# A change to a kernel

A Trainium2 kernel in raw Bass. Each change is traced through the code before it is run; then its result is given, and at the end why.

## The inputs

From the reference program:

~~~python
D_MODEL = 1024
BATCH = 1
SEQ = 512
DEPTH = 2
N_MIXERS = 4
HEAD_DIM = 64
ROPE_THETA = 10000.0
NORM_EPS = 1e-6
PLE_DIM = 256
Q_BLOCK = 128
NEG_INF = -1e30
DIFF_HEADS = D_MODEL // (2 * HEAD_DIM)
DIFF_VDIM = 2 * HEAD_DIM
DIFF_IN = 4 * DIFF_HEADS * HEAD_DIM + DIFF_HEADS * DIFF_VDIM
DIFF_OUT = DIFF_HEADS * DIFF_VDIM
DIFF_LAMBDA_STD = 0.1
NSA_HEADS = D_MODEL // HEAD_DIM
NSA_GROUPS = 4
NSA_CMP_LEN = 32
NSA_CMP_STRIDE = 16
NSA_CMP_HIDDEN = 128
NSA_SLC_BLOCK = 64
NSA_TOPN = 16
NSA_N_LOCAL = 2
NSA_WINDOW = 512
NSA_Q_CHUNK = 16
NSA_FORCE_BONUS = 1e4
NSA_IN = NSA_HEADS * HEAD_DIM + 6 * NSA_GROUPS * HEAD_DIM + 3 * NSA_HEADS
NSA_OUT = NSA_HEADS * HEAD_DIM
MOBA_HEADS = D_MODEL // HEAD_DIM
MOBA_BLOCK = 256
MOBA_TOPK = 3
MOBA_Q_CHUNK = 8
MOBA_IN = 3 * MOBA_HEADS * HEAD_DIM
MOBA_OUT = MOBA_HEADS * HEAD_DIM
DIL_PATTERNS = ((128, 1), (512, 4), (2048, 16))
DIL_HEADS = 8
DIL_Q_BLOCK = 64
DIL_IN = len(DIL_PATTERNS) * 3 * DIL_HEADS * HEAD_DIM
~~~

The reference program's inputs, by name, type and shape:

~~~text
x: float32 [1, 512, 1024]
p: float32 [2, 1, 512, 256]
positions: int32 [1, 512]
norm_gains: float32 [2, 4, 1024]
ple_norm_g: float32 [2, 1024]
ple_gate_w: float32 [2, 1024, 1024]
ple_proj_w: float32 [2, 256, 1024]
ffn_w_up: float32 [2, 1024, 5632]
ffn_conv_w: float32 [2, 3, 5632]
ffn_conv_b: float32 [2, 5632]
ffn_w_down: float32 [2, 2816, 1024]
diff_w_in: float32 [1, 1024, 3072]
diff_w_out: float32 [1, 1024, 1024]
diff_lam_q1: float32 [1, 64]
diff_lam_k1: float32 [1, 64]
diff_lam_q2: float32 [1, 64]
diff_lam_k2: float32 [1, 64]
diff_subln_g: float32 [1, 128]
nsa_w_in: float32 [1, 1024, 2608]
nsa_w_out: float32 [1, 1024, 1024]
nsa_ck_pos: float32 [1, 32, 64]
nsa_ck_w1: float32 [1, 32, 64, 128]
nsa_ck_w2: float32 [1, 128, 64]
nsa_cv_pos: float32 [1, 32, 64]
nsa_cv_w1: float32 [1, 32, 64, 128]
nsa_cv_w2: float32 [1, 128, 64]
moba_w_in: float32 [0, 1024, 3072]
moba_w_out: float32 [0, 1024, 1024]
dil_w_in: float32 [0, 1024, 4608]
dil_w_out: float32 [0, 512, 1024]
~~~

## The kernel

This version passes the check below. Parts that the changes do not touch are left out, as marked.

~~~python
from contextlib import ExitStack, contextmanager
import math
import numpy as np
import concourse.bass as bass
import concourse.mybir as mybir
F32 = mybir.dt.float32
F32R = mybir.dt.float32r
BF16 = mybir.dt.bfloat16
I32 = mybir.dt.int32
ALU = mybir.AluOpType
ACT = mybir.ActivationFunctionType
AX = mybir.AxisListType
P = 128
SEQ = 512
D = 1024
TT = SEQ // P
KT = D // P
HEAD = 64
HALF = D // 2
# ... lines 20 to 27 left out
GROUPS = 4
GHEADS = D // HEAD // GROUPS
ORDER = (0, 3, 1, 2)
DEEP = 3
CMP_LEN = 32
CMP_STRIDE = 16
N_CMP = (SEQ - CMP_LEN) // CMP_STRIDE + 1
N_PAD = 32
# ... lines 36 to 41 left out
PARTS = 4
# ... lines 43 to 59 left out
class Chain:
    def __init__(self, engine, sem):
        self.engine, self.sem, self.base, self.n = engine, sem, 0, 0
    def step(self, ins):
        ins.then_inc(self.sem, 1)
        self.n += 1
# ... lines 66 to 68 left out
    def wait(self, last):
        self.engine.wait_ge(self.sem, self.base + self.n - last)
    @contextmanager
    def loop(self, start, end, per):
        before = self.base + self.n
# ... lines 74 to 78 left out
def trunk(nc, x_in, w_in, const_in, gain_in, conv_in, subln_in, lam_in, pos_in, pT_in, w1_in,
          cpos_in, w2_in, out):
    ctx = ExitStack()
    with ctx:
# ... lines 83 to 85 left out
        nT_hi = sb("nT_hi", [P, KT, SEQ], F32R)
        nT_lo = sb("nT_lo", [P, KT, SEQ], F32R)
# ... lines 88 to 90 left out
        cosT = sb("cosT", [P, SEQ])
        sinT = sb("sinT", [P, SEQ])
# ... lines 93 to 107 left out
        y0 = sb("y0", [P, TT, HALF])
        nm = sb("nm", [P, TT, 2])
# ... lines 110 to 114 left out
        cst = sb("cst", [P, 3, TT * GHEADS])
        def overlay(*parts):
            with ExitStack() as on:
                return [sb(*part, on=on) for part in parts]
        const, pos_i, ang, turn, xn0, red, lam_v, lam_p = overlay(
            ("const", [P, C_ALL], F32), ("pos_i", [P, SEQ], I32), ("ang", [P, SEQ], F32),
            ("turn", [P, SEQ], F32), ("xn0", [P, TT, D], F32), ("red", [P, SEQ], F32), ("lam_v", [P, 4, HEAD], F32), ("lam_p", [P, 2, HEAD], F32))
        (V, oT0_hi, oT0_lo, qT0, qT1, kT0, kT1, sh, t1, pr, amix, pT, o_raw, o_nrm, o_sq) = overlay(
            ("V", [P, TT, D], F32), ("oT0_hi", [P, KT, SEQ], F32R), ("oT0_lo", [P, KT, SEQ], F32R),
            ("qT0", [P, SEQ], F32), ("qT1", [P, SEQ], F32), ("kT0", [P, SEQ], F32), ("kT1", [P, SEQ], F32),
            ("sh", [P, SEQ], F32), ("t1", [P, SEQ], F32),
            ("pr", [P, 2, SEQ], F32), ("amix", [P, 2, SEQ], F32), ("pT", [P, 2, SEQ], F32),
            ("o_raw", [P, TT, P], F32), ("o_nrm", [P, TT, P], F32), ("o_sq", [P, TT, P], F32))
        qT, kT = [qT0, qT1], [kT0, kT1]
        hT_hi, hT_lo = overlay(("hT_hi", [P, FT, SEQ], F32R), ("hT_lo", [P, FT, SEQ], F32R))
        room = ("xn", [P, D], F32)
        xn, pe_raw, pe_hi, pe_lo, sg = overlay(
# ... lines 132 to 156 stand in the diff
        A, B = [banks_a[:, n, :] for n in range(4)], [banks_b[:, n, :] for n in range(4)]
        names = """
        x_in0 x_in1 x_in2 x_in3 consts_in gain_in gpost_in conv_in lamv_in pos_in sub_in
        w_in0 w_in1 w_in2 w_in3 w_hi_done w_lo_done units_done tile_done
        consts_ready rope_in rope_tab lam_sum lam_exp lam_ready
        std_done xn_done xT_done nhi_done nlo_done x_updated
        ysq_done y0_done ystd_done xfirst_done v_done
        qrope_done krope_done scores_done negmax_done probs_done mix_done mixT_done ovar_done orinv_done pT_done pv_done
# ... lines 165 to 174 stand in the diff
        S = {n: ctx.enter_context(nc.semaphore(n)) for n in names}
        block = ctx.enter_context(nc.Block())
        def tok(t):
# ... lines 178 to 183 stand in the diff
            if q == 0:
                return ((A[0], A[1]), (A[2], A[3]), (B[0], B[1]), (B[2], B[3]))[t]
            return (B[2], B[3]) if t == TT - 1 else (B[0], B[1])
        def normed(q, t):
            return xn0[:, t, :] if q == 0 else xn[:, :]
        @block.sync
        def _(sp):
# ... lines 191 to 194 left out
            with sp.Fori(1, UNITS // RAW) as i:
                for r in range(RAW):
                    sp.wait_ge(S["w_lo_done"], i * (PARTS * RAW) + PARTS * (r + 1 - RAW))
                    sp.dma_start(w_raw[r][:, :], w_in[bass.ds(i * RAW + r, 1), :, :].rearrange("a p n -> (a p) n"))\
# ... lines 199 to 207 left out
        def _(pool):
            chain = Chain(pool, S["chain_pool"])
            link = chain.link
            for n, c in enumerate((-0.5, 1.5)):
                link(pool.memset(coef[:, n, :], c))
            def low(k, slot, u1, parts=range(PARTS)):
                pool.wait_ge(S["w_hi_done"], u1)
                for part in parts:
                    cols = slice(part * D // PARTS, (part + 1) * D // PARTS)
                    pool.tensor_tensor(w_lo[slot][:, cols], w_raw[k % RAW][:, cols], w_hi[slot][:, cols].bitcast(F32),
                                       ALU.subtract).then_inc(S["w_lo_done"], 1)
# ... lines 219 to 225 left out
            def o_normed(h):
# ... lines 227 to 229 left out
                for n in range(NEWTON):
                    link(pool.tensor_tensor(e, y, y, ALU.mult))
                    link(pool.tensor_tensor(e, e, v, ALU.mult))
                    link(pool.tensor_tensor(e, e, coef[:, 1, :], ALU.add))
                    last = pool.tensor_tensor(y, y, e, ALU.mult)
                    if n < NEWTON - 1:
                        link(last)
                last.then_inc(S["orinv_done"], 1)
# ... lines 238 to 253 left out
            def weigh(g, n):
                m, c, k = sequence[n]
                qt = ORDER[k]
                width = (qt + 1) * P
                pool.wait_ge(S["gstat_done"], 16 * g + n + 1)
                for j in range(2):
                    cols = gp[:, n % DEEP, j, 0:width]
                    gate = gates[:, qt, bass.ds(12 * g + (3 * (2 * m + j) + 1 + c), 1)]
                    pool.tensor_scalar(cols, cols, grec[:, n % 4, j:j + 1], gate, ALU.mult, ALU.mult)\
                        .then_inc(S["gnorm_done"], 1)
# ... lines 264 to 274 left out
        def _(act):
            chain = Chain(act, S["chain_act"])
            link = chain.link
            def signal(ins, name, value):
                ins.then_inc(S[name], 1)
                act.wait_ge(S[name], value)
            def w_high(u, i=0, per=0):
# ... lines 282 to 286 left out
                act.activation(w_hi[u % RING][:, :], w_raw[u % RAW][:, :], ACT.Copy).then_inc(S["w_hi_done"], 1)
# ... lines 288 to 357 left out
            def mlp(layer, name):
                U = PLAN[name]
                def pair(i, p, peeled):
# ... lines 361 to 462 left out
            def exps(h, p, qt):
                for c in range(2):
# ... lines 465 to 469 left out
                    signal(act.activation((scores, pr[:, qt % 2, 0:n])[c], scores, ACT.Exp,
                                          bias=nm[:, qt, c:c + 1],
                                          accum_out=sums[:, p, qt, c:c + 1]),
# ... lines 473 to 490 left out
            def head(h, p, first=False, keys=True, queries=True, i=0, per=0, u=0):
# ... lines 492 to 502 left out
                if not first:
# ... lines 504 to 511 left out
            head(0, 0, first=True, u=UH + 3)
            with chain.loop(0, (DIFF_HEADS - 4) // 2, 2) as i:
# ... lines 514 to 528 left out
            for dst, src in ((w1k[:, :, :], w1_in[0, :, :, :]), (w1v[:, :, :], w1_in[1, :, :, :]), (w2[:, :, :], w2_in),
                             (KR[:, :, GROUPS, :], cpos_in[0, :, :, :]), (VR[:, :, GROUPS, :], cpos_in[1, :, :, :])):
                act.dma_start(dst, src).then_inc(S["cmpw_in"], 16)
            gains(4, None)
            for g in range(GROUPS):
                w_high(PLAN["cmp"] + RING + g)
                for odd in range(2):
                    act.activation(VR[side(odd), :, g, :], by_token(A[g][HEAD:P, :], odd), ACT.Copy)\
                        .then_inc(S["shifted_done"], 1)
            w_high(PLAN["cmp"] + RING + GROUPS)
            act.wait_ge(S["units_done"], PLAN["branch"] + 1)
            signal(act.activation(gT[:, :], B[2], ACT.Sigmoid), "gsig_done", 1)
            act.wait_ge(S["pad_ready"], 1)
            for n, (kv, dst) in enumerate(((1, hid_v), (0, hid_k))):
                act.wait_ge(S["hid_done"], n + 1)
                link(act.activation(cbias[:, kv:kv + 1], A[kv][:, GROUPS * N_CMP:GROUPS * N_CMP + 1], ACT.Copy))
                signal(act.activation(dst[:, :, 0:N_CMP], A[kv][:, 0:GROUPS * N_CMP].rearrange("p (g n) -> p g n", g=GROUPS),
                                      ACT.Gelu_apprx_tanh, bias=cbias[:, kv:kv + 1]), "gelc_done", n + 1)
            act.wait_ge(S["gatesT_done"], 1)
            link(act.activation(gates[:, :, :], A[3].rearrange("p (t n) -> p t n", t=TT)[:, :, 0:3 * D // HEAD],
                                ACT.Copy))
            act.wait_ge(S["kv_done"], 2)
            for m in range(2):
                chain.step(act.activation(kcmp[side(m), :, :], A[2][0:HEAD, 0:P].rearrange("p (g n) -> p g n", g=GROUPS),
                                          ACT.Copy))
# ... lines 554 to 588 stand in the diff
                        signal(act.activation(Q[2 * n + m][side(m), :], B[n][side(m), :], ACT.Copy), "ghi_done",
# ... lines 590 to 596 stand in the diff
                w_high(u + 2, i, per)
                act.wait_ge(S["groupkv_done"], 3 * g + 3)
                for c in range(2):
                    signal(act.activation(Kh[side(c), c, :], B[2][side(c), :], ACT.Copy), "ghi_done", 8 * g + 4 + c + 1)
                for c in range(2):
                    signal(act.activation(Kh[side(1 - c), c, :], Kh[side(c), c, :].bitcast(F32), ACT.Copy), "ghi_done",
                           8 * g + 6 + c + 1)
                act.wait_ge(S["glo_done"], 6 * g + 6)
                for c in range(2):
                    signal(act.activation(Kl[side(1 - c), c, :], Kl[side(c), c, :].bitcast(F32), ACT.Copy), "gkx_done",
# ... lines 607 to 637 stand in the diff
            output_norm(3, 4, "down1", FT, 5)
            embed(1, None, 5)
        @block.vector
        def _(dve):
            chain = Chain(dve, S["chain_dve"])
            link = chain.link
            def signal(ins, name, value):
                ins.then_inc(S[name], 1)
                dve.wait_ge(S[name], value)
            def prepare(q, t):
                if t == 0:
                    dve.wait_ge(S["gain_in"], 16 * (q + 1))
                elif q:
# ... lines 651 to 653 left out
                for half in range(2):
                    cols = slice(HALF * half, HALF * half + HALF)
                    dve.scalar_tensor_tensor(normed(q, t)[:, cols], x[:, t, cols], rinv[:, t:t + 1], g_pre[:, cols],
                                             ALU.mult, ALU.mult).then_inc(S["xn_done"], 1)
            def nT_low(q, t):
                for b, bank in enumerate(xT_banks(q, t)):
                    dve.wait_ge(S["nhi_done"], 8 * q + 2 * t + b + 1)
                    signal(dve.tensor_tensor(nT_lo[:, 4 * b:4 * b + 4, tok(t)],
                                             bank.rearrange("p (k n) -> p k n", k=4),
                                             nT_hi[:, 4 * b:4 * b + 4, tok(t)].bitcast(F32), ALU.subtract),
                           "nlo_done", 8 * q + 2 * t + b + 1)
            def output_norm(r, phase, name, n, q):
                U = PLAN[name]
                dve.wait_ge(S["gpost_in"], 16 * (r + 1))
                for t in range(TT):
                    dve.wait_ge(S["ysq_done"], 4 * r + t + 1)
                    signal(dve.tensor_tensor(y0[:, t, :], B[t], g_post[:, 0:HALF], ALU.mult), "y0_done", 4 * r + t + 1)
                def update(t):
# ... lines 672 to 674 left out
                    dve.scalar_tensor_tensor(x[:, t, 0:HALF], y0[:, t, :], scale, x[:, t, 0:HALF], ALU.mult, ALU.add)\
                        .then_inc(S["xfirst_done"], 1)
                    link(dve.scalar_tensor_tensor(A[t], A[t], scale, g_post[:, HALF:D], ALU.mult, ALU.mult))
                    signal(dve.tensor_tensor(x[:, t, HALF:D], x[:, t, HALF:D], A[t], ALU.add), "x_updated",
# ... lines 679 to 697 left out
            def mlp(layer, name):
                def pair(i, p):
                    j = 2 * i + p
                    def taps(v, dst, bank):
# ... lines 702 to 705 left out
                        last = dve.scalar_tensor_tensor(dst[:, 2:SEQ], bank[:, 0:SEQ - 2], conv[:, bass.ds(4 * f, 1)],
# ... lines 707 to 783 left out
            def maxima(qt, b, scores, negmax, step):
                n = (qt + 1) * P
                dve.wait_ge(S[scores], 2 * step + 2)
# ... lines 787 to 800 left out
            def o_variance(h, p):
# ... lines 802 to 809 left out
                signal(dve.tensor_scalar(y, y, -1.0, float(0x5F3759DF), ALU.mult, ALU.add), "ovar_done", h + 1)
            def oT_low(h):
                dve.wait_ge(S["oThi_done"], h + 1)
                signal(dve.scalar_tensor_tensor(
                    oT0_lo[:, bass.ds(h, 1), :].rearrange("p a n -> p (a n)"), A[2][:, :], subg[:, :],
                    oT0_hi[:, bass.ds(h, 1), :].rearrange("p a n -> p (a n)").bitcast(F32), ALU.mult, ALU.subtract),
# ... lines 816 to 820 left out
            def head(h, p, first=False, keys=True, queries=True):
# ... lines 822 to 825 left out
                if not first:
# ... lines 827 to 833 left out
                if not first:
# ... lines 835 to 840 left out
            head(0, 0, first=True)
            with chain.loop(0, (DIFF_HEADS - 4) // 2, 2 * (12 + 3 + 3 + 5)) as i:
# ... lines 843 to 852 left out
            for g in range(GROUPS):
                dve.wait_ge(S["units_done"], PLAN["cmp"] + g + 1)
                bank = A[g][0:HEAD, :]
                link(dve.tensor_tensor(kt1[:, :], bank, sinT[0:HEAD, :], ALU.mult))
                chain.step(dve.tensor_tensor(bank, bank, cosT[0:HEAD, :], ALU.mult))
                link(dve.stream_shuffle(ksh[:, :], kt1[:, :], [(n + 16) % 32 for n in range(32)]))
                for odd in range(2):
# ... lines 860 to 873 stand in the diff
                U = PLAN["group"]
                flat = "p t h n -> p (t h) n"
                def over_heads(mask):
# ... lines 877 to 886 stand in the diff
                    signal(dve.reciprocal(grec[:, n % 4, :], grec[:, n % 4, :]), "gstat_done", 16 * g + n + 1)
# ... lines 888 to 895 stand in the diff
                            signal(dve.tensor_tensor(Q[2 * n + m][side(1 - m), :], B[n][side(m), :],
                                                     Q[2 * n + m][side(m), :].bitcast(F32), ALU.subtract), "glo_done",
                                   6 * g + 2 * n + m + 1)
                    if n == 1 and first:
                        dve.wait_ge(S["kchi_done"], 1)
                        dve.tensor_tensor(kc[:, :, 1, :], kcmp[:, :, :], kc[:, :, 0, :].bitcast(F32), ALU.subtract)\
                            .then_inc(S["kclo_done"], 1)
                        dve.wait_ge(S["cm_in"], 16)
                        link(dve.tensor_scalar(cm[:, 1, :], cm[:, 0, :], -MASKED, MASKED, ALU.mult, ALU.add))
                for c in range(2):
                    dve.wait_ge(S["ghi_done"], 8 * g + 4 + c + 1)
                    dve.tensor_tensor(Kl[side(c), c, :], B[2][side(c), :], Kh[side(c), c, :].bitcast(F32),
                                      ALU.subtract).then_inc(S["glo_done"], 1)
                dve.wait_ge(S["csc_done"], g + 1)
                for m in range(2):
                    ts_ = slice(2 * m, 2 * m + 2)
                    both = A[m].rearrange("p (t h b n) -> p t h b n", t=2, h=GHEADS, b=2)
                    for b, other in ((1, over_heads(cm[:, 1, :])[:, ts_]), (0, sc[:, ts_, :, :])):
                        link(dve.tensor_tensor(sc[:, ts_, :, :], both[:, :, :, b, :], other, ALU.add))
                link(dve.tensor_reduce(cst[:, 0, :], sc[:, :, :, :].rearrange(flat), AX.X, ALU.max))
                signal(dve.tensor_tensor(sc[:, :, :, :].rearrange(flat), sc[:, :, :, :].rearrange(flat),
                                         cst[:, 0, :].unsqueeze(2).broadcast_to([P, TT * GHEADS, N_PAD]), ALU.subtract),
                       "cexp_in", g + 1)
                gmaxima(0)
                dve.wait_ge(S["cexp_done"], g + 1)
                signal(dve.tensor_tensor(pc[:, :, :, :], pc[:, :, :, :], over_heads(cm[:, 0, :]), ALU.mult),
                       "cm_done", g + 1)
                link(dve.tensor_reduce(cst[:, 1, :], pc[:, :, :, :].rearrange(flat), AX.X, ALU.add))
                link(dve.tensor_scalar(cst[:, 1, :], cst[:, 1, :], 1e-30, None, ALU.max))
                link(dve.reciprocal(cst[:, 2, :], cst[:, 1, :]))
                of_heads = cst[:, 2, :].rearrange("p (t h) -> p t h", t=TT)
                link(dve.tensor_tensor(
                    of_heads, of_heads,
                    gates[:, :, bass.ds(12 * g, 12)].rearrange("p t (h b) -> p t h b", b=3)[:, :, :, 0], ALU.mult))
# ... lines 930 to 951 stand in the diff
            embed(1, None, 5)
        @block.tensor
        def _(pe):
            def weights(u):
                pe.wait_ge(S["w_lo_done"], u * PARTS)
            def transpose(dst, src):
                return pe.matmul(dst, src, ident[:, :], start=True, stop=True, is_transpose=True)
            def transposes(q, t):
                if q and t < TT - 1:
                    pe.wait_ge(S["nlo_done"], 8 * q + 2 * t)
                for b, bank in enumerate(xT_banks(q, t)):
                    pe.wait_ge(S["xn_done"], 8 * q + 2 * t + b + 1)
                    for k in range(4):
                        m = transpose(bank[:, k * P:(k + 1) * P], normed(q, t)[:, (4 * b + k) * P:(4 * b + k + 1) * P])
                    m.then_inc(S["xT_done"], 1)
            def features(bank, slot, rhs_hi, rhs_lo, part=None, cols=slice(0, SEQ), passes=None):
# ... lines 968 to 972 left out
                for k, pas in steps:
                    w = (w_hi, w_hi, w_lo)[pas][slot]
                    r = (rhs_hi, rhs_lo, rhs_hi)[pas]
                    m = pe.matmul(bank[:, cols], w[:, k * P:(k + 1) * P], r[:, k, cols], start=(k, pas) == (0, 0),
                                  stop=(k, pas) == (KT - 1, 2))
                return m
            def tokens(bank, slot, c, lhs_hi, lhs_lo, kk, t, n_k, passes=range(3)):
                for pas in passes:
                    w = (w_hi, w_lo, w_hi)[pas][slot]
                    a = (lhs_hi, lhs_hi, lhs_lo)[pas]
                    m = pe.matmul(bank[:, :], a[:, kk, tok(t)], w[:, c * HALF:(c + 1) * HALF],
# ... lines 984 to 997 left out
            def by_tile(U, units, banks, lhs_hi, lhs_lo, n_k, within, at, free=None):
# ... lines 999 to 1029 left out
            def feature_part(U):
                return lambda n, m, passes: features(A[n], (U + n) % RING, nT_hi, nT_lo,
                                                     cols=slice(256 * m, 256 * m + 256), passes=passes)
# ... lines 1033 to 1103 left out
            def scores(h, p, qt):
# ... lines 1105 to 1107 left out
                for c in range(2):
                    rows = slice(HEAD * c, HEAD * c + HEAD)
# ... lines 1110 to 1172 left out
            head(0, 0, first=True)
# ... lines 1174 to 1190 left out
            features(B[2], U % RING, nT_hi, nT_lo).then_inc(S["units_done"], 1)
            pe.wait_ge(S["shifted_done"], 2 * GROUPS)
            pe.wait_ge(S["cmpw_in"], 80)
            for kv, w1, Z in ((1, w1v, VR), (0, w1k, KR)):
                pe.wait_ge(S["kr_done"], 4 if kv else 2 * GROUPS)
                for m in range(CMP_LEN // 2):
                    at = m // (CMP_STRIDE // 2)
                    ins = pe.matmul(A[kv][:, 0:(GROUPS + 1) * N_CMP], w1[:, m, :],
                                    Z[:, m % (CMP_STRIDE // 2), :, at:at + N_CMP],
                                    start=m == 0, stop=m == CMP_LEN // 2 - 1)
                ins.then_inc(S["hid_done"], 1)
            pe.wait_ge(S["gsig_done"], 1)
            pe.wait_ge(S["pad_ready"], 1)
            for t in range(TT):
                m = transpose(A[3][:, tok(t)], gT[:, tok(t)])
            m.then_inc(S["gatesT_done"], 1)
            def compressed_kv():
                pe.wait_ge(S["gelc_done"], 2)
                pe.matmul(A[2][0:HEAD, 0:P], w2[:, 0, :], hid_k[:, :, :].rearrange("p g n -> p (g n)"), start=True,
                          stop=True).then_inc(S["kv_done"], 1)
                for g in range(GROUPS):
                    m = pe.matmul(A[2][0:N_PAD, P + HEAD * g:P + HEAD * g + HEAD], hid_v[:, g, :], w2[:, 1, :],
                                  start=True, stop=True)
                m.then_inc(S["kv_done"], 1)
            def group(g, first):
# ... lines 1216 to 1225 stand in the diff
                            m = pe.matmul(A[t // 2][:, n * 2 * N_PAD:(n + 1) * 2 * N_PAD], Q[h][:, tok(t)],
                                          kc[:, bass.ds(g, 1), :, :].rearrange("p a b n -> p (a b n)"), start=True,
                                          stop=True)
                    m.then_inc(S["csc_done"], 1)
                def cturn():
                    pe.wait_ge(S["cp_done"], g + 1)
                    for t in range(TT):
                        m = transpose(A[3][:, tok(t)], pc[:, t, :, :].rearrange("p h n -> p (h n)"))
                    m.then_inc(S["cpT_done"], 1)
                def vturn():
                    pe.wait_ge(S["vT_done"], g + 1)
                    for t in range(TT):
# ... lines 1238 to 1247 stand in the diff
                    width = (qt + 1) * P
                    if n == 0:
                        pe.wait_ge(S["ghi_done"], 8 * g + 8)
                        pe.wait_ge(S["gkx_done"], 2 * g + 2)
                    elif n > 1:
                        pe.wait_ge(S["gprobs_done"], 32 * g + 2 * (n - 1))
                    for j in range(2):
                        for K in (Kh, Kl):
                            pe.matmul(B[2 * (n % 2) + j][:, 0:width], Q[2 * m + j][:, tok(qt)], K[:, c, 0:width],
                                      start=K is Kh, stop=False)
# ... lines 1258 to 1284 stand in the diff
                    weights(4 * g + (U + n + 1))
                    features(B[n], (U + n) % RING, nT_hi, nT_lo).then_inc(S["units_done"], 1)
                    if n == 0 and first:
                        compressed_kv()
                    if n == 2:
                        compressed_scores()
                weights(4 * g + (U + 4))
                for part in range(2):
                    features(A[2], (U + 3) % RING, nT_hi, nT_lo, part)
                gscores(0)
                features(A[2], (U + 3) % RING, nT_hi, nT_lo, 2).then_inc(S["units_done"], 1)
# ... lines 1296 to 1311 stand in the diff
                if n == 3:
                    pe.wait_ge(S["goTlo_done"], 2 * GROUPS)
            output(PLAN["out1"], 8, 4, oT1_hi, oT1_lo, KT, 2, last_pairs)
            mlp(1, "up1", 4)
            down(1, "down1", 5, 3)
            embed(1, None, 5)
# ... lines 1318 to 1323 left out
def rotary(w):
    k, n = w.shape
    return w.reshape(k, n // HEAD, 2, 2, 16).transpose(0, 1, 3, 2, 4).reshape(k, n)
def pack(i):
    H = 2 * DIFF_HEADS * HEAD
# ... lines 1329 to 1333 left out
    kv = GROUPS * HEAD
    at = D + kv * np.arange(7)
    part = {n: nw[:, at[j]:at[j + 1]] for j, n in enumerate(("kc", "vc", "ks", "vs", "kw", "vw"))}
    for n in ("kc", "ks", "kw"):
        part[n] = rotary(part[n])
    pair = lambda a, b, g: np.concatenate([part[a][:, g * HEAD:(g + 1) * HEAD], part[b][:, g * HEAD:(g + 1) * HEAD]], 1)
    for layer in range(LAYERS):
        if layer == 1:
            units += [by_features(pair("kc", "vc", g)) for g in range(GROUPS)]
            wide = np.zeros((D, P), np.float32)
            wide[:, :3 * D // HEAD] = nw[:, at[6]:]
            units.append(by_features(wide))
            nq = by_features(rotary(nw[:, :D]))
            for g in range(GROUPS):
                units += [nq[2 * g:2 * g + 2], by_features(pair("ks", "kw", g)), by_features(pair("vs", "vw", g))]
# ... lines 1349 to 1355 left out
def constants():
    c = np.zeros((P, C_ALL), np.float32)
    row = np.arange(P) % HEAD
    freq = 16 * (row // 32) + row % 16
    c[:, C_INV] = np.float32(THETA) ** (-(2 * freq).astype(np.float32) / np.float32(HEAD))
# ... lines 1361 to 1364 left out
    last = np.arange(N_PAD) * CMP_STRIDE + CMP_LEN - 1
# ... lines 1366 to 1402 left out
~~~

## The check

Each version is built for the chip and then run in the instruction-level simulator with its race detector on. The run must end, and the outputs must be finite and agree with the reference within bounds. A version can fail by a data race, a semaphore race, a deadlock, NaN or inf, wrong values, a read of memory that it has not written, or a refusal by the build. The simulator fills memory that was never written with NaN and refuses most reads of bytes that still belong to an earlier tile.

## Change 1, to the kernel above

~~~diff
--- before.py
+++ after.py
@@ -132,25 +132,29 @@
             room, ("pe_raw", [P, 2, SEQ], F32), ("pe_hi", [P, 2, SEQ], F32R), ("pe_lo", [P, 2, SEQ], F32R),
             ("sg", [P, TT, HALF], F32))
         keep1 = [("oT1_hi", [P, KT, SEQ], F32R), ("oT1_lo", [P, KT, SEQ], F32R),
-                 ("kcmp", [P, GROUPS, N_PAD], F32), ("kc", [P, GROUPS, 2, N_PAD], F32R), ("Vblk", [P, GROUPS, GHEADS * HEAD], F32),
+                 ("kcmp", [P, GROUPS, N_PAD], F32), ("kc", [P, GROUPS, 2, N_PAD], F32R), ("Vc", [P, GROUPS, 2 * HEAD], F32R),
                  ("gates", [P, TT, 3 * D // HEAD], F32)]
-        (_, oT1_hi, oT1_lo, kcmp, kc, Vblk, gates, w1k, w1v, KR, VR, hid_k, hid_v, w2, cbias, gT, ksh, kt1) = overlay(
+        (_, oT1_hi, oT1_lo, kcmp, kc, Vc, gates, w1k, w1v, KR, VR, hid_k, hid_v, w2, cbias, gT, ksh, kt1) = overlay(
             ("room_cmp", *room[1:]), *keep1, ("w1k", [P, CMP_LEN // 2, CMP_HIDDEN], F32), ("w1v", [P, CMP_LEN // 2, CMP_HIDDEN], F32),
             ("KR", [P, CMP_STRIDE // 2, GROUPS + 1, N_PAD], F32), ("VR", [P, CMP_STRIDE // 2, GROUPS + 1, N_PAD], F32),
             ("hid_k", [P, GROUPS, N_PAD], F32), ("hid_v", [P, GROUPS, N_PAD], F32),
             ("w2", [P, 2, HEAD], F32), ("cbias", [P, 2], F32), ("gT", [P, SEQ], F32),
             ("ksh", [HEAD, SEQ], F32), ("kt1", [HEAD, SEQ], F32))
-        (_, _, _, _, _, _, _, cm, Vg, Kh, Kl, Q0, Q1, Q2, Q3, gp, gpT, sc, pc, pcT, gsum, grec) = overlay(
+        (_, _, _, _, _, _, _, cm, Vs, Kh, Kl, Q0, Q1, Q2, Q3, gp, gpT_hi, gpT_lo, pcT_hi, pcT_lo, gsum, grec) = overlay(
             ("room_group", *room[1:]), *[("again_" + n, s, d) for n, s, d in keep1],
-            ("cm", [P, 2, TT * N_PAD], F32), ("Vg", [P, TT, P], F32),
+            ("cm", [P, 2, TT * N_PAD], F32), ("Vs", [P, TT, 2, 2 * HEAD], F32R),
             ("Kh", [P, 2, SEQ], F32R), ("Kl", [P, 2, SEQ], F32R),
             ("Q0", [P, SEQ], F32R), ("Q1", [P, SEQ], F32R), ("Q2", [P, SEQ], F32R), ("Q3", [P, SEQ], F32R),
-            ("gp", [P, DEEP, 2, SEQ], F32), ("gpT", [P, 2, 2, SEQ], F32),
-            ("sc", [P, TT, GHEADS, N_PAD], F32), ("pc", [P, TT, GHEADS, N_PAD], F32),
-            ("pcT", [P, TT, P], F32), ("gsum", [P, 4, 2], F32), ("grec", [P, 4, 2], F32))
+            ("gp", [P, DEEP, 2, SEQ], F32), ("gpT_hi", [P, DEEP, SEQ], F32R), ("gpT_lo", [P, DEEP, SEQ], F32R),
+            ("pcT_hi", [P, SEQ], F32R), ("pcT_lo", [P, SEQ], F32R), ("gsum", [P, 4, 2], F32), ("grec", [P, 4, 2], F32))
         Q = [Q0, Q1, Q2, Q3]
-        vT = y0[:, 0, :]
+        vT, oT = y0[:, 0, :], y0[:, 1, :]
+        sc, pc = [y0[:, n, :].rearrange("p (t h n) -> p t h n", t=TT, h=GHEADS) for n in (2, 3)]
         sequence = [(m, c, k) for m in range(2) for c in range(2) for k in range(TT)]
+        chunks = [(n, kb, min(2, ORDER[k] + 1 - kb)) for n, (m, c, k) in enumerate(sequence)
+                  for kb in range(0, ORDER[k] + 1, 2)]
+        CHUNKS = len(chunks)
+        chunks_of = [[i for i in range(CHUNKS) if chunks[i][0] == n] for n in range(len(sequence))]
         gsh, gt1 = xn[:, 0:SEQ], xn[:, SEQ:2 * SEQ]
         banks_a = ctx.enter_context(nc.psum_tensor("banks_a", [P, 4, 512], F32))
         banks_b = ctx.enter_context(nc.psum_tensor("banks_b", [P, 4, 512], F32))
@@ -165,10 +169,10 @@
         oraw_done onrm_done oT_done oThi_done oTlo_done
         aff_done gateconv_done conv_done gelu_done h_done hhi_done hlo_done
         ple_in pehi_done pelo_done sig_done xhalf_done
-        cmpw_in kr_done shifted_done gsig_done gatesT_done hid_done gelc_done kv_done kvc_done kchi_done kclo_done pad_ready cm_in
-        groupkv_done ghi_done glo_done gkx_done vT_done vTt_done vg_done
-        csc_done cexp_in cexp_done cm_done cp_done cpT_done cpTc_done
-        gscores_done gnegmax_done gprobs_done gstat_done gnorm_done gT_done gpTa_done gpTv_done gpv_done
+        cmpw_in kr_done shifted_done gsig_done gatesT_done hid_done gelc_done kv_done kvc_done vclo_done kchi_done kclo_done pad_ready cm_in
+        groupkv_done ghi_done glo_done gkx_done vT_done vTt_done vshi_done vslo_done
+        csc_done cexp_in cexp_done cm_done cp_done cpT_done cpThi_done cpTlo_done
+        gscores_done gnegmax_done gprobs_done gstat_done gnorm_done gT_done gpThi_done gpTlo_done gpv_done gspill_done gfold_done cv_done
         goThi_done goTlo_done
         out_done chain_act chain_dve chain_pool
         """.split()
@@ -178,6 +182,10 @@
             return slice(t * P, (t + 1) * P)
         def side(m):
             return slice(m * HEAD, (m + 1) * HEAD)
+        def of_half(cols):
+            return cols.rearrange("p (b t q) -> p b t q", b=2, t=2)
+        def of_head(rows, j):
+            return banks_a[rows, 0:2, :].rearrange("p b (t j q) -> p j b t q", t=2, j=2)[:, j]
         def by_token(cols, odd):
             return cols.rearrange("p (n j o) -> p o j n", j=CMP_STRIDE // 2, o=2)[:, odd, :, :]
         def xT_banks(q, t):
@@ -554,35 +562,43 @@
             chain.wait(0)
             signal(act.activation(kc[:, :, 0, :], kcmp[:, :, :], ACT.Copy), "kchi_done", 1)
             for h in range(GHEADS):
-                signal(act.activation(Vblk[32 * h:32 * h + 32, :, HEAD * h:HEAD * h + HEAD],
+                signal(act.activation(Vc[N_PAD * h:N_PAD * h + N_PAD, :, 0:HEAD],
                                       A[2][0:N_PAD, P:P + GROUPS * HEAD].rearrange("p (g n) -> p g n", g=GROUPS),
                                       ACT.Copy), "kvc_done", h + 1)
+            act.wait_ge(S["vclo_done"], 1)
+            for h in range(1, GHEADS):
+                signal(act.activation(Vc[N_PAD * h:N_PAD * h + N_PAD, :, HEAD:2 * HEAD],
+                                      Vc[0:N_PAD, :, HEAD:2 * HEAD].bitcast(F32), ACT.Copy), "kvc_done", GHEADS + h)
             act.dma_start(cm[:, 0, :], const_in[:, C_CMP:C_ALL]).then_inc(S["cm_in"], 16)
-            def goT_high(pair, m):
-                act.wait_ge(S["gpv_done"], 8 * pair + 8)
-                signal(act.activation(oT1_hi[:, bass.ds(pair, 1), :].rearrange("p a n -> p (a n)"),
-                                      A[m], ACT.Copy), "goThi_done", pair + 1)
+            def spill(pair):
+                act.wait_ge(S["gpv_done"], (CHUNKS // 2) * pair + CHUNKS // 2)
+                for j in range(2):
+                    signal(act.activation(of_half(oT[side(j), :]), of_head(side(1), j), ACT.Copy), "gspill_done",
+                           2 * pair + j + 1)
+            def goT_high(pair):
+                act.wait_ge(S["gfold_done"], 2 * pair + 2)
+                signal(act.activation(oT1_hi[:, bass.ds(pair, 1), :].rearrange("p a n -> p (a n)"), oT, ACT.Copy),
+                       "goThi_done", pair + 1)
             def group(g, first, i=0, u=0, per=0):
-                def gexps(n):
+                def gexps(n, j):
                     m, c, k = sequence[n]
                     qt = ORDER[k]
                     width = (qt + 1) * P
-                    for j in range(2):
-                        act.wait_ge(S["gnegmax_done"], 16 * g + n + 1)
-                        if n >= DEEP:
-                            act.wait_ge(S["gT_done"], 32 * g + 2 * (n - DEEP + 1))
-                        elif not first:
-                            act.wait_ge(S["gT_done"], 32 * g)
-                        signal(act.activation(gp[:, n % DEEP, j, 0:width], B[2 * (n % 2) + j][:, 0:width], ACT.Exp,
-                                              bias=nm[:, qt, j:j + 1], accum_out=gsum[:, n % 4, j:j + 1]),
-                               "gprobs_done", 32 * g + (2 * n + j + 1))
-                def gp_turned(n):
-                    width = (ORDER[sequence[n][2]] + 1) * P
-                    act.wait_ge(S["gT_done"], 32 * g + (2 * n + 1))
-                    if not (first and n < 2):
-                        act.wait_ge(S["gpv_done"], 16 * g + (n - 1))
-                    signal(act.activation(gpT[:, n % 2, 0, 0:width], A[2][:, 0:width], ACT.Copy), "gpTa_done",
-                           16 * g + n + 1)
+                    act.wait_ge(S["gnegmax_done"], 16 * g + n + 1)
+                    if n >= DEEP:
+                        act.wait_ge(S["gT_done"], CHUNKS * g + (chunks_of[n - DEEP][-1] + 1))
+                    elif not first:
+                        act.wait_ge(S["gT_done"], CHUNKS * g)
+                    signal(act.activation(gp[:, n % DEEP, j, 0:width], B[2 * (n % 2) + j][:, 0:width], ACT.Exp,
+                                          bias=nm[:, qt, j:j + 1], accum_out=gsum[:, n % 4, j:j + 1]),
+                           "gprobs_done", 32 * g + (2 * n + j + 1))
+                def gpT_high(i):
+                    width = 2 * P * chunks[i][2]
+                    act.wait_ge(S["gT_done"], CHUNKS * g + (i + 1))
+                    if not (first and i < DEEP):
+                        act.wait_ge(S["gpv_done"], CHUNKS * g + (i + 1 - DEEP))
+                    signal(act.activation(gpT_hi[:, i % DEEP, 0:width], A[2 + i % 2][:, 0:width], ACT.Copy),
+                           "gpThi_done", CHUNKS * g + (i + 1))
                 def query_high(n):
                     act.wait_ge(S["groupkv_done"], 3 * g + 1 + n)
                     for m in range(2):
@@ -590,7 +606,7 @@
                                8 * g + 2 * n + m + 1)
                 w_high(u, i, per)
                 if not first:
-                    goT_high(2 * g - 1, 1)
+                    goT_high(2 * g - 1)
                 query_high(0)
                 w_high(u + 1, i, per)
                 query_high(1)
@@ -607,31 +623,36 @@
                            2 * g + c + 1)
                 act.wait_ge(S["cexp_in"], g + 1)
                 signal(act.activation(pc[:, :, :, :], sc[:, :, :, :], ACT.Exp), "cexp_done", g + 1)
-                gexps(0)
+                for j in range(2):
+                    gexps(0, j)
                 act.wait_ge(S["units_done"], PLAN["group"] + 4 * g + 4)
                 signal(act.activation(vT, A[2], ACT.Copy), "vT_done", g + 1)
-                gexps(1)
                 act.wait_ge(S["cpT_done"], g + 1)
-                signal(act.activation(pcT[:, :, :], A[3].rearrange("p (t n) -> p t n", t=TT), ACT.Copy),
-                       "cpTc_done", g + 1)
+                signal(act.activation(pcT_hi[:, :], A[3], ACT.Copy), "cpThi_done", g + 1)
                 act.wait_ge(S["vTt_done"], g + 1)
-                signal(act.activation(Vg[:, :, :], A[2].rearrange("p (t n) -> p t n", t=TT), ACT.Copy),
-                       "vg_done", g + 1)
-                gexps(2)
+                signal(act.activation(Vs[:, :, :, 0:HEAD], A[2].rearrange("p (t c d) -> p t c d", t=TT, c=2), ACT.Copy),
+                       "vshi_done", g + 1)
+                for j in range(2):
+                    gexps(1, j)
                 for n in range(len(sequence)):
-                    gp_turned(n)
-                    if n + DEEP < len(sequence):
-                        gexps(n + DEEP)
+                    for j in range(2):
+                        if j < len(chunks_of[n]):
+                            gpT_high(chunks_of[n][j])
+                        if n + 2 < len(sequence):
+                            gexps(n + 2, j)
+                        if j == 0 and n == 9:
+                            spill(2 * g)
                     if n == 1:
                         w_high(u + 3, i, per)
-                    if n == 9:
-                        goT_high(2 * g, 0)
+                    if n == 10:
+                        goT_high(2 * g)
+                spill(2 * g + 1)
             UG = PLAN["group"] + RING
             group(0, True, u=UG)
             with chain.loop(1, GROUPS, 0) as g:
                 group(g, False, i=g, u=UG, per=4)
             w_high(PLAN["out1"] + RING)
-            goT_high(2 * GROUPS - 1, 1)
+            goT_high(2 * GROUPS - 1)
             output_norm(2, 3, "out1", 8, 4, asked=1)
             gains(5, 3)
             mlp(1, "up1")
@@ -860,14 +881,17 @@
                     signal(dve.tensor_tensor(KR[side(odd), :, g, :], by_token(bank, odd), by_token(ksh[:, :], odd),
                                              ALU.subtract), "kr_done", 2 * g + odd + 1)
                 if g == 0:
-                    for pad in (hid_k[:, :, N_CMP:N_PAD], hid_v[:, :, N_CMP:N_PAD]):
-                        chain.step(dve.memset(pad, 0.0))
+                    chain.step(dve.memset(hid_k[:, :, N_CMP:N_PAD], 0.0))
                     chain.wait(0)
-                    signal(dve.memset(Vblk[:, :, :], 0.0), "pad_ready", 1)
-            def goT_low(pair, m):
+                    signal(dve.memset(hid_v[:, :, N_CMP:N_PAD], 0.0), "pad_ready", 1)
+            def fold(pair):
+                for j in range(2):
+                    dve.wait_ge(S["gspill_done"], 2 * pair + j + 1)
+                    dve.tensor_tensor(of_half(oT[side(j), :]), of_head(side(0), j), of_half(oT[side(j), :]), ALU.add)                        .then_inc(S["gfold_done"], 1)
+            def goT_low(pair):
                 dve.wait_ge(S["goThi_done"], pair + 1)
                 signal(dve.tensor_tensor(
-                    oT1_lo[:, bass.ds(pair, 1), :].rearrange("p a n -> p (a n)"), A[m],
+                    oT1_lo[:, bass.ds(pair, 1), :].rearrange("p a n -> p (a n)"), oT,
                     oT1_hi[:, bass.ds(pair, 1), :].rearrange("p a n -> p (a n)").bitcast(F32), ALU.subtract),
                     "goTlo_done", pair + 1)
             def group(g, first):
@@ -877,10 +901,12 @@
                     return mask.rearrange("p (t n) -> p t n", t=TT).unsqueeze(2).broadcast_to([P, TT, GHEADS, N_PAD])
                 def gmaxima(n):
                     maxima(ORDER[sequence[n][2]], 2 * (n % 2), "gscores_done", "gnegmax_done", 16 * g + n)
-                def gp_turned(n):
-                    width = (ORDER[sequence[n][2]] + 1) * P
-                    dve.wait_ge(S["gT_done"], 32 * g + (2 * n + 2))
-                    signal(dve.tensor_copy(gpT[:, n % 2, 1, 0:width], A[3][:, 0:width]), "gpTv_done", 16 * g + n + 1)
+                def gpT_low(i):
+                    width = 2 * P * chunks[i][2]
+                    dve.wait_ge(S["gpThi_done"], CHUNKS * g + (i + 1))
+                    signal(dve.tensor_tensor(gpT_lo[:, i % DEEP, 0:width], A[2 + i % 2][:, 0:width],
+                                             gpT_hi[:, i % DEEP, 0:width].bitcast(F32), ALU.subtract), "gpTlo_done",
+                           CHUNKS * g + (i + 1))
                 def inverse_sums(n):
                     dve.wait_ge(S["gprobs_done"], 32 * g + (2 * n + 2))
                     link(dve.tensor_scalar(grec[:, n % 4, :], gsum[:, n % 4, :], 1e-30, None, ALU.max))
@@ -888,8 +914,13 @@
                 for n in range(3):
                     dve.wait_ge(S["units_done"], U + 4 * g + (n + 1))
                     rope_in_bank(B[n], B[n], "groupkv_done", 3 * g + n + 1, (gt1, gsh), (SCALE, SCALE, 1.0)[n])
+                    if n == 0 and first:
+                        dve.wait_ge(S["kvc_done"], GHEADS)
+                        signal(dve.tensor_tensor(Vc[0:N_PAD, :, HEAD:2 * HEAD],
+                                                 A[2][0:N_PAD, P:P + GROUPS * HEAD].rearrange("p (g n) -> p g n", g=GROUPS),
+                                                 Vc[0:N_PAD, :, 0:HEAD].bitcast(F32), ALU.subtract), "vclo_done", 1)
                     if n == 0 and not first:
-                        goT_low(2 * g - 1, 1)
+                        goT_low(2 * g - 1)
                     if n < 2:
                         for m in range(2):
                             dve.wait_ge(S["ghi_done"], 8 * g + 2 * n + m + 1)
@@ -930,22 +961,33 @@
                 signal(dve.tensor_tensor(pc[:, :, :, :].rearrange(flat), pc[:, :, :, :].rearrange(flat),
                                          cst[:, 2, :].unsqueeze(2).broadcast_to([P, TT * GHEADS, N_PAD]), ALU.mult),
                        "cp_done", g + 1)
+                dve.wait_ge(S["cpThi_done"], g + 1)
+                signal(dve.tensor_tensor(pcT_lo[:, :], A[3], pcT_hi[:, :].bitcast(F32), ALU.subtract), "cpTlo_done", g + 1)
+                dve.wait_ge(S["vshi_done"], g + 1)
+                signal(dve.tensor_tensor(Vs[:, :, :, HEAD:2 * HEAD], A[2].rearrange("p (t c d) -> p t c d", t=TT, c=2),
+                                         Vs[:, :, :, 0:HEAD].bitcast(F32), ALU.subtract), "vslo_done", g + 1)
+                gmaxima(1)
                 inverse_sums(0)
-                gmaxima(1)
+                gmaxima(2)
                 inverse_sums(1)
-                gmaxima(2)
                 for n in range(len(sequence)):
-                    gp_turned(n)
-                    if n + DEEP - 1 < len(sequence):
-                        inverse_sums(n + DEEP - 1)
-                    if n + DEEP < len(sequence):
-                        gmaxima(n + DEEP)
-                    if n == 9:
-                        goT_low(2 * g, 0)
+                    for j in range(2):
+                        if j < len(chunks_of[n]):
+                            gpT_low(chunks_of[n][j])
+                        if j == 0:
+                            if n == 9:
+                                fold(2 * g)
+                            if n + DEEP < len(sequence):
+                                gmaxima(n + DEEP)
+                    if n + 2 < len(sequence):
+                        inverse_sums(n + 2)
+                    if n == 11:
+                        goT_low(2 * g)
+                fold(2 * g + 1)
             group(0, True)
             with chain.loop(1, GROUPS, 3 * 3 + 4 + 1 + 3 + 1 + 4 * TT) as g:
                 group(g, False)
-            goT_low(2 * GROUPS - 1, 1)
+            goT_low(2 * GROUPS - 1)
             output_norm(2, 3, "out1", 8, 4)
             mlp(1, "up1")
             output_norm(3, 4, "down1", FT, 5)
@@ -1216,10 +1258,10 @@
                 def compressed_scores():
                     pe.wait_ge(S["glo_done"], 6 * g + 4)
                     if first:
-                        pe.wait_ge(S["kvc_done"], GHEADS)
+                        pe.wait_ge(S["kvc_done"], 2 * GHEADS - 1)
                         pe.wait_ge(S["kclo_done"], 1)
                     else:
-                        pe.wait_ge(S["goTlo_done"], 2 * g)
+                        pe.wait_ge(S["gfold_done"], 4 * g)
                     for t in range(TT):
                         for h in range(GHEADS):
                             n = (t % 2) * GHEADS + h
@@ -1238,10 +1280,22 @@
                         m = transpose(A[2][:, tok(t)], vT[:, tok(t)])
                     m.then_inc(S["vTt_done"], 1)
                 def cvalues(m):
-                    pe.wait_ge(S["cpTc_done"], g + 1)
-                    pe.matmul(A[m], Vblk[:, bass.ds(g, 1), 2 * HEAD * m:2 * HEAD * m + 2 * HEAD]
-                              .rearrange("p a n -> p (a n)"), pcT[:, :, :].rearrange("p t n -> p (t n)"), start=True,
-                              stop=False)
+                    pe.wait_ge(S["cpTlo_done"], g + 1)
+                    if m:
+                        pe.wait_ge(S["gfold_done"], 4 * g + 2)
+                    for turn in range(2):
+                        for j in range(2):
+                            t = turn ^ j
+                            bank = A[t].rearrange("p (t j q) -> p j t q", t=2, j=2)
+                            cols = slice(2 * P * t, 2 * P * t + 2 * P)
+                            rows = slice(N_PAD * (2 * m + j), N_PAD * (2 * m + j) + N_PAD)
+                            pe.matmul(bank[:, j], Vc[rows, g, :], pcT_hi[rows, cols], start=turn == 0,
+                                      stop=False)
+                            ins = pe.matmul(bank[0:HEAD, j], Vc[rows, g, 0:HEAD], pcT_lo[rows, cols], start=False,
+                                            stop=False)
+                            ins.then_inc(S["cv_done"], 1)
+                        if turn == 0:
+                            pe.wait_ge(S["cv_done"], 8 * g + 4 * m + 2)
                 def gscores(n):
                     m, c, k = sequence[n]
                     qt = ORDER[k]
@@ -1258,27 +1312,31 @@
                     for j in range(2):
                         pe.matmul(B[2 * (n % 2) + j][:, width - P:width], ident_b[:, :], causal_b[:, :], start=False,
                                   stop=True).then_inc(S["gscores_done"], 1)
-                def gturn(n):
-                    pe.wait_ge(S["gnorm_done"], 32 * g + 2 * n + 2)
-                    if n:
-                        pe.wait_ge(S["gpTa_done"], 16 * g + n)
-                        pe.wait_ge(S["gpTv_done"], 16 * g + n)
+                def gturn(i):
+                    n, kb0, kbs = chunks[i]
+                    if kb0 == 0:
+                        pe.wait_ge(S["gnorm_done"], 32 * g + 2 * n + 2)
+                    if i >= 2:
+                        pe.wait_ge(S["gpTlo_done"], CHUNKS * g + (i - 1))
                     else:
-                        pe.wait_ge(S["vg_done"], g + 1)
-                    for j in range(2):
-                        for kb in range(ORDER[sequence[n][2]] + 1):
-                            m = transpose(A[2 + j][:, kb * P:(kb + 1) * P], gp[:, n % DEEP, j, kb * P:(kb + 1) * P])
-                        m.then_inc(S["gT_done"], 1)
-                def gvalues(n):
+                        pe.wait_ge(S[("vslo_done", "cpTlo_done")[i]], g + 1)
+                    for kb in range(kbs):
+                        for j in range(2):
+                            m = transpose(A[2 + i % 2][:, (2 * kb + j) * P:(2 * kb + j + 1) * P],
+                                          gp[:, n % DEEP, j, (kb0 + kb) * P:(kb0 + kb + 1) * P])
+                    m.then_inc(S["gT_done"], 1)
+                def gvalues(i):
+                    n, kb0, kbs = chunks[i]
                     m, c, k = sequence[n]
                     qt = ORDER[k]
-                    pe.wait_ge(S["gpTa_done"], 16 * g + n + 1)
-                    pe.wait_ge(S["gpTv_done"], 16 * g + n + 1)
-                    for kb in range(qt + 1):
-                        for j in range(2):
-                            ins = pe.matmul(A[m][side(j), tok(qt)], Vg[:, kb, side(c)],
-                                            gpT[:, n % 2, j, kb * P:(kb + 1) * P], start=False,
-                                            stop=c == 1 and k == TT - 1 and kb == qt)
+                    pe.wait_ge(S["gpTlo_done"], CHUNKS * g + (i + 1))
+                    cols = slice(2 * P * (qt % 2), 2 * P * (qt % 2) + 2 * P)
+                    for kb in range(kbs):
+                        at = slice(2 * P * kb, 2 * P * kb + 2 * P)
+                        pe.matmul(A[qt // 2][0:HEAD, cols], Vs[:, kb0 + kb, c, 0:HEAD], gpT_lo[:, i % DEEP, at],
+                                  start=False, stop=False)
+                        ins = pe.matmul(A[qt // 2][:, cols], Vs[:, kb0 + kb, c, :], gpT_hi[:, i % DEEP, at], start=False,
+                                        stop=c == 1 and kb0 + kb == qt and qt in ORDER[2:])
                     ins.then_inc(S["gpv_done"], 1)
                 U = PLAN["group"]
                 for n in range(3):
@@ -1296,16 +1354,17 @@
                 gscores(1)
                 cturn()
                 vturn()
-                cvalues(0)
-                cvalues(1)
                 gscores(2)
-                for n in range(len(sequence)):
-                    gturn(n)
-                    if n + DEEP < len(sequence):
-                        gscores(n + DEEP)
-                    if n:
-                        gvalues(n - 1)
-                gvalues(len(sequence) - 1)
+                for i in range(CHUNKS + 2):
+                    if i < CHUNKS:
+                        gturn(i)
+                        n = chunks[i][0]
+                        if i == chunks_of[n][-1] and n + DEEP < len(sequence):
+                            gscores(n + DEEP)
+                    if i in (2, 2 + CHUNKS // 2):
+                        cvalues(i // 12)
+                    if i >= 2:
+                        gvalues(i - 2)
             for g in range(GROUPS):
                 group(g, g == 0)
             def last_pairs(n):
~~~

### Trace

1. The diff, hunk by hunk.
- Overlays: `Vblk` becomes `Vc` [P,4,128] F32R. `Vg` becomes `Vs` [P,4,2,128] F32R. `gpT` becomes `gpT_hi/lo` [P,3,512], `pcT` becomes `pcT_hi/lo`. `oT`, `sc`, `pc` move into `y0[:,1..3]`. `chunks` is new.
- Semaphores: `vclo_done`, `vshi/vslo_done`, `cpThi/cpTlo_done`, `gpThi/gpTlo_done`, `gspill_done`, `gfold_done`, `cv_done`.
- Helpers `of_half` and `of_head` (the latter a view over A[0], A[1]).
- ACT: `Vc` fill, `spill`, `goT_high` from `oT`, `gexps(n, j)`, `gpT_high(i)`, new group order.
- DVE: `Vblk` memset gone, `fold`, `goT_low` from `oT`, `gpT_low`, `Vc`/`pcT`/`Vs` low parts, new order.
- PE: waits of `compressed_scores`, new `cvalues`, `gturn(i)`, `gvalues(i)`, loop over `CHUNKS + 2`.

2. Chunk count. ORDER (0,3,1,2) gives 1, 2, 1, 2 chunks per (m,c), so 6 each and CHUNKS = 24. chunks_of: n0=[0], n1=[1,2], n2=[3], n3=[4,5], n7=[10,11], n8=[12], n9=[13,14], n10=[15], n15=[22,23]. Chunks 0..11 belong to m=0. `cvalues(i // 12)` runs at i=2 (m=0) and i=14 (m=1), each just before gvalues(0) and gvalues(12). These agree.

3. Space. In the group overlay, per partition, the changes are `Vc` −2 KiB, `Vs` +2, `gpT` 8→12 (+4), `pcT` +2, `sc`/`pc` −4. Net +2 KiB. The total cannot be formed, because lines are left out.

4. Operand types. `Vc`, `Vs`, `gpT_*` and `pcT_*` are all F32R on both matmul operands. Each is written by ACT or DVE under the F32R name. DVE `fold` takes one PSUM input (`of_head`) and one SBUF input, which is legal.

5. The rows of `cvalues`. `rows = slice(N_PAD * (2 * m + j), ...)` starts at partitions 0 and 32 for m=0, and 64 and 96 for m=1. K is 32, and lhsT and rhs start on the same partition. The Trainium skill, TensorE: Matmul & The Clock Gate, allows tile positions 0/32/64/96 matching the operands' start, so the chip takes row 96. Whether the builder takes an operand starting at 96 together with M=128 float32r is not shown. The skill does not say more.

6. Row tiles into one bank. In turn 0, j=0 writes A[0] and j=1 writes A[1]. `pe.wait_ge(S["cv_done"], 8 * g + 4 * m + 2)` separates turn 1, where the banks swap. Each cvalues call gives 4 increments, so 8 per group, and the value matches. Does the next K=128 matmul collide? gvalues(0) writes A[0] right after turn 1 with no wait on `cv_done` reaching +4. The Trainium skill, PSUM — Partial Sum Buffer, names collisions between different row tiles of one tiling mode. A full-array matmul overlaps rows 0..31 and 32..63 and follows in program order. The risk is small but open.

7. Accumulate bits. Turn 0 hi has `start=True` with M=128, which clears the whole bank's bits. It writes the j columns (two runs of 128). Turn 1 has `start=False` on the other j columns, whose bits are clear, so it overwrites. The lo matmul on rows 0:64 then adds. gvalues adds onto set bits. Column layout is (t, j, q): cvalues writes column t'*256 + j*128, and gvalues cols start at 256*(qt%2) with rhs [j0|j1] from gturn's `(2 * kb + j) * P`. `of_head` reads "(t j q)" and `of_half` orders tokens b,t,q. The layouts match. `stop` falls on qt 1 and 2, the last writers of A[0] and A[1] at c=1.

8. `Vc` coverage. ACT writes hi for all four row blocks (kvc 1..4). DVE writes lo rows 0:32 after `kvc_done >= 4`. ACT copies lo to rows 32..127 after `vclo_done` (kvc 5..7). PE waits for `2 * GHEADS - 1` = 7. Every byte is written, so the removed memset is not needed.

9. Can step 8 deadlock? ACT waits for `vclo_done` before its group starts. DVE reaches that line after `units_done >= U+1` and rope n=0. PE features n=0 needs `weights(U+1)`, whose `w_high` ran earlier on ACT (ring ahead). `compressed_kv` follows on PE and needs only `gelc_done`. The chain resolves. A[2] is next overwritten after `compressed_scores`, behind the wait for 7.

10. A[0]/A[1] reuse. `spill(2g)` waits `gpv_done >= 12*pair + 12`, which is 12 for g=0. ACT reads rows 64:128 of j=0, then j=1. DVE `fold` j=0 waits `gspill_done >= 1` and reads rows 0:64 of the same banks while ACT's j=1 read may run. These are different quadrants, and both are reads. The skill's PSUM page measures different quadrants of one bank as clean. A bank-granular detector could object; that is not shown. cvalues(1) waits `gfold_done >= 4g+2`. `compressed_scores` waits `4 * g`. For m=0, cvalues follows DVE's score reads through `cpTlo_done`. Closed.

11. Deadlock near i=14. spill(0) sits on ACT after gpT_high(13) and gexps(11,0). It needs gvalues(11), which is at PE i=13 and needs gpTlo 12. gexps(11,0) needs gmaxima(11), at DVE n=8 after gpT_low(12), and gscores(11) at PE i=12. PE gturn(14) needs gpTlo 13, which is met. DVE n=9 runs gpT_low(13), then fold(0). PE's cvalues(1) then proceeds. gturn(13) needs gnorm for n=9, from inverse_sums(9) at DVE n=7, after gexps(9) at ACT n=7. No cycle. At the start, gexps(2,0) follows gpT_high(0), while gturn(0) needs Pool's weigh(0), behind inverse_sums(0), and `vslo_done`. DVE's gmaxima(2) needs gscores(2), which waits gprobs 2. These are met.

12. gpT slots. gpT_high(i) waits `gpv_done >= i+1-3`, so gvalues(i−3) is finished. For g>0, i=0 this is 24g−2, the reader of chunk 21 (slot 0). gpT_low follows via `gpThi_done`. gturn(i) waits `gpTlo >= i-1` for bank reuse by chunk i−2. The gp slot wait covers the last chunk of n−3. All three close.

13. `oT` hazards. spill(2g+1) overwrites `oT` after goT_low(2g) reads it at DVE n=11. Spill waits gpv 24, which needs gpT_low(23), issued after the signalled goT_low. spill(2g+2) follows goT_low(2g+1) by the same path through gvalues(11). goT_high waits `gfold >= 2*pair+2`, which covers both unsignalled fold writes. goT_low reads behind `goThi_done`. Both folds increment from one FIFO engine.

14. `sc`/`pc` in `y0`, `pcT`, `Vs`. `sc` is first written from PSUM plus mask, so no stale read occurs. pcT_hi of the next group follows cturn, which comes after cvalues(1) on PE. `Vs` follows vturn likewise. A[3] overwrite by the next cturn comes after `cp_done`, which follows gpT_low(23) on DVE. A[2] features follow `glo_done`. The DVE link count of the loop is unchanged: inverse_sums still runs 16 times (0, 1, 2..15). The later `y0` write in output_norm follows PE output, which waits `goTlo_done`.

15. Weighing. No traced wait count, layout or coverage fails on the printed lines. The open risks, in order, are a build refusal of the K=32 float32r matmul from partition 96, a row-tile or shared-bank objection (steps 6 and 10), and space. None is certain. The riskiest new access is the pair of row tiles in `cvalues` swapping banks, closed by `pe.wait_ge(S["cv_done"], 8 * g + 4 * m + 2)`. The forecast is a pass, with refusal the likeliest alternative.

Verdict before the run: it passes the check (chance of passing: 57 in 100).

### Result

The version passed the check. It also gave the right result on a Trainium2 chip.

## Why change 1 passed

A near version failed with a data race:

~~~text
PsumBankConflict: PSUM bank conflict (core 0): DVE READ(banks_a) and the earlier Activation READ(banks_a) both use PSUM bank 2, partitions 0-31, and nothing orders them: the earlier instruction is Activation instruction #500 and engine DVE is only synchronized with Activation instructions through #498.
Prior Instruction I-1991 : ACT Activation wait:S[kvc_done]>=2 out=[dt.float32r@Vc_set+32768:[[512, 32], [128, 4], [1, 64]]] in=[dt.float32@banks_a_set+1152:[[2048, 32], [1, 256]], 0, 1, 0] func=ActivationFunctionType.Copy  update:S[kvc_done]++1
[cut]
~~~

From that version to this one (the hunks that bear on the fault; 3 others are left out):

~~~diff
--- before.py
+++ after.py
@@ -916,5 +916,5 @@
                     rope_in_bank(B[n], B[n], "groupkv_done", 3 * g + n + 1, (gt1, gsh), (SCALE, SCALE, 1.0)[n])
                     if n == 0 and first:
-                        dve.wait_ge(S["kvc_done"], 1)
+                        dve.wait_ge(S["kvc_done"], GHEADS)
                         signal(dve.tensor_tensor(Vc[0:N_PAD, :, HEAD:2 * HEAD],
                                                  A[2][0:N_PAD, P:P + GROUPS * HEAD].rearrange("p (g n) -> p g n", g=GROUPS),
~~~

The weakest place was the new DVE read of the compressed values in A[2]. ACT copies `A[2][0:N_PAD, P:P + GROUPS * HEAD]` four times, once per row block of `Vc`, and raises `kvc_done` 1 to 4. DVE reads the same bank and partitions to form the low part.

The near version waited `dve.wait_ge(S["kvc_done"], 1)`. That covers the data, since the subtraction needs only rows 0:32 of `Vc`, but nothing ordered the DVE read after ACT's copies for h=1..3, which read the same bank. The message shows this: DVE READ against Activation READ on "PSUM bank 2, partitions 0-31", and I-1991 waits `kvc_done>=2`, and its output starts at `Vc_set+32768`, partition 64 at 512 elements a row, so it is the copy for h=2.

The rule comes from the Trainium skill, PSUM — Partial Sum Buffer: two engines on one bank and quadrant at once collide, reads against reads included, and colliding readers mostly get wrong data. The message agrees with it.

The passing version waits `dve.wait_ge(S["kvc_done"], GHEADS)`, which is 4, so all four PSUM reads have completed. The three later ACT copies read `Vc` in SBUF, behind `vclo_done`. The old kernel had no DVE reader of the compressed values in A[2]. This change added it.

The trace in hindsight. Step 8 decided it by quoting the wait `kvc_done >= 4`, but only as coverage of `Vc`. It did not test the ACT and DVE reads of A[2] as a bank conflict, which is what that value prevents. Step 15 named `cvalues` as the riskiest access instead.

The result settles the open doubts: the build took the matmul from partition 96 (step 5), space sufficed (step 3), and the detector raised nothing on gvalues(0) after turn 1 (step 6) or on spill against fold in different quadrants (step 10). The chip run gave the right result. Step 3 and the `w_high` order in step 9 rested on left-out lines.

To carry over. When a change adds a second engine reading a PSUM region, check that every access by the first engine to that bank and 32-partition quadrant, reads included, is ordered before or after the new read, not just the copy whose data it needs.
